# A change to a kernel

A Trainium2 kernel in Tile for eight cores. Each change is traced through the code before it is run; then its result is given, and at the end why.

## The inputs

From the reference program:

~~~python
D_MODEL = 1024
BATCH = 1
SEQ = 512
DEPTH = 1
HEAD_DIM = 64
POOL_WINDOWS = (2, 4, 8, 16)
POOL_WIDTH = D_MODEL // 4
POOL_GROUP = POOL_WIDTH // len(POOL_WINDOWS)
RWKV_WIDTH = 3 * D_MODEL // 8
RWKV_HEADS = RWKV_WIDTH // HEAD_DIM
DECAY_LORA = 64
ICLR_LORA = 64
GATE_LORA = 128
VRES_LORA = 32
RWKV_GN_EPS = 64e-5
RWKV_COLS = 3 * RWKV_WIDTH + DECAY_LORA + ICLR_LORA + GATE_LORA
MLSTM_WIDTH = D_MODEL - POOL_WIDTH - RWKV_WIDTH
MLSTM_HEADS = MLSTM_WIDTH // HEAD_DIM
MLSTM_CONV = 4
MLSTM_CHUNK = 64
MLSTM_COLS = 4 * MLSTM_WIDTH + 2 * MLSTM_HEADS
D_MIX = POOL_WIDTH + RWKV_WIDTH + MLSTM_WIDTH
D_IN = POOL_WIDTH + RWKV_COLS + MLSTM_COLS
N_EXPERTS = 32
TOP_K = 4
D_FF = D_MODEL
SWIGLU_LIMIT = 7.0
SWIGLU_ALPHA = 1.702
MOE_BLOCK = 256
LN_EPS = 1e-5
DEEPNORM_ALPHA = (2 * DEPTH) ** 0.25
DEEPNORM_BETA = (8 * DEPTH) ** -0.25
kernel_name = 'hybrid_pool_rwkv7_mlstm_moe_deepnorm'
F32 = jnp.float32
~~~

The reference program's inputs, by name, type and shape, before any split over the cores:

~~~text
x: bfloat16 [1, 512, 1024]
w_in: bfloat16 [1, 1024, 3212]
pool_w: bfloat16 [1, 4, 64, 64]
pool_scale: bfloat16 [1, 256]
rwkv_mu: bfloat16 [1, 1408]
rwkv_w0: bfloat16 [1, 384]
rwkv_w2: bfloat16 [1, 64, 384]
rwkv_a0: bfloat16 [1, 384]
rwkv_a2: bfloat16 [1, 64, 384]
rwkv_g2: bfloat16 [1, 128, 384]
rwkv_kk_scale: bfloat16 [1, 384]
rwkv_ka: bfloat16 [1, 384]
rwkv_rk: bfloat16 [1, 6, 64]
rwkv_lnx_g: bfloat16 [1, 384]
rwkv_lnx_b: bfloat16 [1, 384]
rwkv_v0: bfloat16 [0, 384]
rwkv_v1: bfloat16 [0, 1024, 32]
rwkv_v2: bfloat16 [0, 32, 384]
mlstm_conv_w: bfloat16 [1, 4, 768]
mlstm_conv_b: bfloat16 [1, 768]
mlstm_b_i: bfloat16 [1, 6]
mlstm_b_f: bfloat16 [1, 6]
mlstm_norm_g: bfloat16 [1, 384]
w_out: bfloat16 [1, 1024, 1024]
ln1_g: bfloat16 [1, 1024]
ln1_b: bfloat16 [1, 1024]
router_w: bfloat16 [1, 1024, 32]
router_b: bfloat16 [1, 32]
w_gate_up: bfloat16 [1, 32, 1024, 2048]
b_gate_up: bfloat16 [1, 32, 2048]
w_down: bfloat16 [1, 32, 1024, 1024]
b_down: bfloat16 [1, 32, 1024]
ln2_g: bfloat16 [1, 1024]
ln2_b: bfloat16 [1, 1024]
~~~

## The kernel

This version passes the check below. Parts that the changes do not touch are left out, as marked.

~~~python
import ml_dtypes
import numpy as np
import concourse.bass as bass
import concourse.tile as tile
from concourse import mybir
A = mybir.AluOpType
AF = mybir.ActivationFunctionType
F32 = mybir.dt.float32
BF = mybir.dt.bfloat16
ALPHA = 2.0 ** 0.25
CAP = 128
GROUPS = [list(range(8))]
def input_shard_spec():
    ax = ("core_a", "core_b", "hbm")
    return {
        "w_gate_up": (None, ax, None, None),
        "w_down": (None, ax, None, None),
        "b_gate_up": (None, ax, None),
    }
def _consts():
    p = np.arange(128)
    q, r = p // 64, p % 64
    same = (q[:, None] == q[None, :])
# ... lines 24 to 34 left out
    cols["iota"] = np.tile(np.arange(CAP)[None, :], (128, 1))
    cols["caus"] = le
    cols["rst"] = np.tile((np.arange(256) % 64 != 0)[None, :], (128, 1))
# ... lines 38 to 42 left out
    f["avg"] = 0.5 * (r[:, None] == r[None, :])
    def pack(d, dt):
        off, o = {}, 0
        for k, v in d.items():
            off[k] = (o, v.shape[1])
            o += v.shape[1]
        return off, np.concatenate([np.asarray(v, np.float32) for v in d.values()], 1).astype(dt)
# ... lines 50 to 59 left out
def kernel(tc, ins, outs, dbg=None):
    nc = tc.nc
    mm = nc.tensor.matmul
    act = nc.scalar.activation
    dve, pool_e, sc = nc.vector, nc.gpsimd, nc.scalar
# ... lines 65 to 70 left out
    def dump(name, ap):
        if dbg is not None and dbg.get("name") == name:
            nc.gpsimd.dma_start(out=dbg["out"](ap), in_=ap)
    ctxs = []
    def openp(name, space="sb", bufs=1, **kw):
        g = (tc.sbuf_pool if space == "sb" else tc.psum_pool)(name=name, bufs=bufs, **kw)
        ctxs.append(g)
        return g, g.__enter__()
    _perg, per = openp("per")
    _wpg, wp = openp("wts")
    dnp = None
    _psg, psp = openp("ps", "ps", bufs=8)
    def ps(name, dt=F32):
        return psp.tile([128, 512 if dt == F32 else 1024], dt, name=name, tag="ps")
    def bcast(ap, shape):
        return ap.to_broadcast(shape)
    cb = per.tile([128, ba.shape[1]], BF, name="cb")
    cf = per.tile([128, fa.shape[1]], F32, name="cf")
    def C(k):
        o, n = bo[k]
        return cb[:, o:o + n]
    def CF(k):
        o, n = fo[k]
        return cf[:, o:o + n]
    yall = per.tile([128, 8, 64], BF, name="yall")
    allh = per.tile([128, 4, 2, 512], BF, name="allh")
    gm = per.tile([128, 4, 4], F32, name="gm")
    hf = per.tile([128, 512], F32, name="hf")
    hb = per.tile([128, 512], BF, name="hb")
    lnp = per.tile([128, 4, 512], BF, name="lnp")
    rw = per.tile([128, 8, 32], F32, name="rw")
    rb = per.tile([128, 32], BF, name="rb")
    bgu_r = per.tile([64, 128], BF, name="bgu_r")
    bgu = per.tile([128, 64], F32, name="bgu")
    bgu1 = per.tile([128, 64], F32, name="bgu1")
    bdn = per.tile([32, 1024], BF, name="bdn")
    gT = per.tile([32, 64], BF, name="gT")
    prjA = wp.tile([128, 8192], BF, name="wgu", tag="wgu", bufs=6)
    prjB = wp.tile([128, 8192], BF, name="wgu", tag="wgu", bufs=6)
# ... lines 110 to 114 left out
    wo = wp.tile([128, 8, 1024], BF, name="wdn", tag="wdn", bufs=1)
    mixg, mx = openp("mix")
    tpg, tp = openp("tmp", bufs=2)
    pw = mx.tile([64, 138], BF, name="pw")
    cw = mx.tile([128, 5], BF, name="cw")
    mugd = mx.tile([128, 1], BF, name="mugd")
    bif = mx.tile([128, 2], BF, name="bif")
    rows = mx.tile([128, 3, 64], BF, name="rows")
    w2bd = mx.tile([128, 2, 128], BF, name="w2bd")
    g2 = mx.tile([128, 64], BF, name="g2")
    pwt = mx.tile([128, 2, 64], BF, name="pwt")
    psc = mx.tile([128, 2], BF, name="psc")
    rct = mx.tile([128, 2, 64], F32, name="rct")
    xr = mx.tile([128, 512], BF, name="xr")
    rwb = mx.tile([128, 8, 32], BF, name="rwb")
    w_in = ins["w_in"]
    ld = nc.sync.dma_start
# ... lines 132 to 136 left out
        ld(out=x_sb[:, b, :], in_=ins["x"][0, b * 128:(b + 1) * 128, :])
    la(out=cb[:], in_=cb_d[:, :])
    def wsl(o, n, dyn):
        src = w_in[0, :, bass.ds(h * dyn + o, n)] if dyn else w_in[0, :, o:o + n]
        return src.rearrange("(k p) n -> p k n", p=128)
    ld(out=Wh[:, :, 192:448], in_=wsl(R0 + 1152, 256, 0))
    for c0, o in ((64, R0 + 384), (0, R0), (128, R0 + 768)):
        ld(out=Wh[:, :, c0:c0 + 64], in_=wsl(o, 64, 64))
    for i in (2, 3, 0, 1):
        ld(out=Wh[:, :, 448 + 64 * i:512 + 64 * i], in_=wsl(Q0 + 384 * i, 64, 64))
    with nc.allow_non_contiguous_dma(reason="gate columns"):
        ld(out=Wg, in_=wsl(Q0 + 1536, 12, 0))
    ld(out=Wp[:], in_=wsl(0, 256, 0))
    def hsl(name):
        return ins[name][0, bass.ds(h * 64, 64)].unsqueeze(1)
    with nc.allow_non_contiguous_dma(reason="small params"):
# ... lines 153 to 163 left out
        for j, n in enumerate(("mlstm_b_i", "mlstm_b_f")):
            lg_(out=bif[:, j:j + 1], in_=ins[n][0, bass.ds(h, 1)].partition_broadcast(128))
        for j in range(2):
            lg_(out=cw[64 * j:64 * j + 64, 0:4], in_=ins["mlstm_conv_w"][0, :, bass.ds(h * 64 + 384 * j, 64)].rearrange("t c -> c t"))
            lg_(out=cw[64 * j:64 * j + 64, 4:5], in_=ins["mlstm_conv_b"][0, bass.ds(h * 64 + 384 * j, 64)].unsqueeze(1))
    def late_loads():
        ld(out=cf[:], in_=cf_d[:, :])
        for g in range(2):
            ld(out=pwt[64 * g:64 * g + 64, :, :], in_=ins["pool_w"][0, g:4:2, :, :].rearrange("j c d -> c j d"))
        ld(out=rct[:], in_=rc_d[bass.ds(pid, 1), :, :].rearrange("a p (j t) -> p (a j) t", j=2))
        with nc.allow_non_contiguous_dma(reason="small params"):
            ld(out=psc[:], in_=ins["pool_scale"][0, :].rearrange("(j c) -> c j", j=2))
        ld(out=g2[:], in_=ins["rwkv_g2"][0, :, bass.ds(h * 64, 64)])
        for j, n in enumerate(("rwkv_lnx_g", "rwkv_lnx_b", "mlstm_norm_g")):
            ld(out=rows[:, j, :], in_=ins[n][0, bass.ds(h * 64, 64)].partition_broadcast(128))
    def later_loads():
        ld(out=rwb[:], in_=ins["router_w"][0, :, :].rearrange("(k p) e -> p k e", p=128))
        for dh in range(2):
            ld(out=xr[64 * dh:64 * dh + 64, :], in_=ins["x"][0, bass.ds(pid * 64, 64), 512 * dh:512 * dh + 512])
        for j, n in enumerate(("ln1_g", "ln1_b", "ln2_g", "ln2_b")):
            for dh in range(2):
                ld(out=lnp[64 * dh:64 * dh + 64, j, :], in_=ins[n][0, 512 * dh:512 * dh + 512].partition_broadcast(64))
        ld(out=rb[:], in_=ins["router_b"][0, :].partition_broadcast(128))
        ld(out=bgu_r[:], in_=ins["b_gate_up"][0, :, :].rearrange("e (b f) -> (e b) f", f=128))
        ld(out=bdn[:], in_=ins["b_down"][0, :, :])
    wgu, wdn, wld = [None] * 4, [None] * 4, []
    def wdma(out, in_):
        i = nc.sync.dma_start(out=out, in_=in_)
        if len(wld) >= 6:
            tc.add_manual_dep(i.ins, wld[-6].ins.name, mybir.DependencyInfo(mybir.DependencyClass.Sync, mybir.DependencyReason.DATA), reason="throttle")
        wld.append(i)
    def load_gu(e):
        wgu[e] = []
        src = ins["w_gate_up"][0, e, :, :].rearrange("(k p) (t q n) -> p k t q n", p=128, t=2, q=2)
        for q in range(2):
            t = wp.tile([128, 8192], BF, name="wgu", tag="wgu", bufs=6)
            w = t[:].rearrange("p (k t n) -> p k t n", k=8, t=2)
            wgu[e].append(w)
            for k in range(0, 8, 2):
                for t_ in range(2):
                    wdma(w[:, k:k + 2, t_, :], src[:, k:k + 2, t_, q, :])
    def load_dn(e):
        t = wp.tile([128, 8, 1024], BF, name="wdn", tag="wdn", bufs=1) if e % 2 == 0 else wp2.tile([128, 8, 1024], BF, name="wdn", tag="wdn2")
        wdn[e] = t[:]
        src = ins["w_down"][0, e, :, :].rearrange("(k p) n -> p k n", p=128)
        for k in range(0, 8, 2):
            wdma(wdn[e][:, k:k + 2, :], src[:, k:k + 2, :])
    late_loads()
    load_gu(0)
    later_loads()
    wdma(wo[:, 0:2, :], ins["w_out"][0, 0:256, :].rearrange("(j p) n -> p j n", p=128))
    for g in range(2):
        for j in range(2):
            wdma(wo[64 * g:64 * g + 64, 2 + 3 * j:5 + 3 * j, :], ins["w_out"][0, 256 + 384 * g + 192 * j:448 + 384 * g + 192 * j, :].rearrange("(j p) n -> p j n", p=64))
    load_gu(1)
    man = tc.manual_schedule(engines={mybir.EngineType.Activation})
    f2 = lambda a: a.rearrange("p a b -> p (a b)")
    ident = C("ident")
    ALL = slice(0, 128)
    Hs = [slice(0, 64), slice(64, 128)]
    def t32(name, tag=None, dt=F32):
        return mx.tile([128, 4, 64], dt, name=name, tag=tag or name)
    def bdt(name, shape):
        t = mx.tile(shape, BF, name=name)
        dve.memset(t[:], 0.0)
        return t
# ... lines 230 to 233 left out
    eps = mx.tile([128, 4], F32, name="eps")
    for j, v in enumerate((64e-5, 1e-5, 1.0, float(15 * np.log(2.0)))):
        dve.memset(eps[:, j:j + 1], v)
    epl = per.tile([128, 1], F32, name="epl")
    dve.memset(epl[:], 1e-5)
    Va = mx.tile([128, 4, 65], BF, name="Va")
    dve.memset(Va[:, :, 64:65], 1.0)
    man.__enter__()
    nc.scalar.preload_act_table_set("exp_and_others")
    n_ev = 0
    for b in range(4):
        for kh in range(2):
            pt = ps("xt", BF)
            for k4 in range(4):
                k = kh * 4 + k4
                nc.tensor.transpose(pt[:, k4 * 128:(k4 + 1) * 128], x_sb[:, b, k * 128:(k + 1) * 128], ident)
            dst = xT[:, kh * 4:kh * 4 + 4, 16 + 128 * b:144 + 128 * b]
            src = pt[:, 0:512].rearrange("p (k t) -> p k t", k=4)
            if n_ev % 2:
                sc.copy(dst, src)
            else:
                dve.tensor_copy(dst, src)
            n_ev += 1
    pp = ps("par")
    mm(pp[:, 0:138], lhsT=C("dup")[0:64, :], rhs=pw[:], start=True, stop=True)
    par = mx.tile([128, 10], F32, name="par")
    dve.tensor_copy(par[:], pp[:, 0:10])
    for g in range(2):
        sc.copy(w2bd[Hs[g], :, Hs[g]], pp[Hs[g], 10:138].rearrange("p (j n) -> p j n", j=2))
    par2 = mx.tile([128, 10], F32, name="par2")
    dve.tensor_scalar(par2[:], par[:], -1.0, 1.0, op0=A.mult, op1=A.add)
    hpar = mx.tile([128, 10], F32, name="hpar")
    dve.tensor_scalar(hpar[:], par[:], 0.5, None, op0=A.mult)
    kab = mx.tile([128, 1], F32, name="kab")
    dve.tensor_scalar(kab[:], par[:, 8:9], -0.5, 1.0, op0=A.mult, op1=A.add)
    def win(k, s, n, w, stride=128):
        a = xT[:, k, s:s + w]
        return bass.AP(a.tensor, a.offset, [list(a.ap[0]), [stride, n], [1, w]])
    def proj_par(c0, name):
        pt = ps(name)
        v = pt[:, 0:260].rearrange("p (n w) -> p n w", n=4)
        for k in range(8):
            for q in range(2):
                mm(v[64 * q:64 * q + 64], lhsT=Wh[:, k, c0:c0 + 64], rhs=win(k, 15 + 64 * q, 4, 65), start=k == 0, stop=k == 7)
        return v
    def mix(v, i, out_list):
        t = tp.tile([128, 4, 64], F32, name="mixt", tag="mixt")
        act(t[:], v[:, :, 0:64], AF.Copy, scale=par[:, i:i + 1])
        for (o, s) in out_list:
            dve.scalar_tensor_tensor(o, v[s, :, 1:65], par2[s, i:i + 1], t[s], op0=A.mult, op1=A.add)
    wdp = proj_par(192, "wd")
    adp = proj_par(256, "ad")
    wdm = t32("wdm", dt=BF)
    mix(wdp, 3, [(wdm[:], ALL)])
    adm = t32("adm", dt=BF)
    mix(adp, 4, [(adm[:], ALL)])
    thb = t32("thb", dt=BF)
    act(thb[:], wdm[:], AF.Tanh)
    kp = proj_par(64, "k")
# ... lines 293 to 295 left out
    tw, ta = t32("tw"), t32("ta")
    act(f2(tw[:]), zp[:, 0:256], AF.Tanh, scale=0.5, bias=hpar[:, 5:6])
    act(f2(ta[:]), zp[:, 256:512], AF.Tanh, scale=0.5, bias=hpar[:, 6:7])
    km = t32("km")
    mix(kp, 1, [(km[:], ALL)])
    lw = t32("lw")
    cdec = -0.5 * float(np.exp(-0.5))
    dve.tensor_scalar(lw[:], tw[:], cdec, cdec, op0=A.mult, op1=A.add)
    G = t32("G")
    dve.tensor_tensor_scan(f2(G[:]), C("rst"), f2(lw[:]), 0.0, op0=A.mult, op1=A.add)
    Gm1 = t32("Gm1", "tw")
    pool_e.tensor_tensor(Gm1[:], G[:], lw[:], op=A.subtract)
    sqk = t32("sqk", dt=BF)
    act(sqk[:], km[:], AF.Square, scale=par[:, 7:8])
    rp = proj_par(0, "r")
    vp = proj_par(128, "v")
    sp_ = ps("ssum")
    mm(sp_[:, 0:256], lhsT=C("obd"), rhs=f2(sqk[:]), start=True, stop=True)
    kq = t32("kq")
    pool_e.tensor_scalar(kq[:], ta[:], hpar[:, 8:9], kab[:], op0=A.mult, op1=A.add)
    ssm = t32("ssm", "lw")
    rm = t32("rm")
    eP, eN, ePm = t32("eP"), t32("eN"), t32("ePm")
    mix(rp, 0, [(rm[:], ALL)])
    mix(vp, 2, [(Vbd[s, :, s], s) for s in Hs])
    dve.tensor_scalar(f2(ssm[:]), sp_[:, 0:256], 1e-24, None, op0=A.max)
    cwf = mx.tile([128, 5], F32, name="cwf")
    dve.tensor_copy(cwf[:], cw[:])
    gdp = mx.tile([128, 2], F32, name="gdp")
    dve.tensor_copy(gdp[:, 0:1], mugd[:])
    dve.tensor_scalar(gdp[:, 1:2], mugd[:], -1.0, 1.0, op0=A.mult, op1=A.add)
    sgd = mx.tile([128, 512], BF, name="sgd")
    def gate_proj(hf_):
        gp = ps("gd")
        for k in range(8):
            mm(gp[:, 0:257], lhsT=Wh[:, k, 320:448], rhs=xT[:, k, 15 + 256 * hf_:272 + 256 * hf_], start=k == 0, stop=k == 7)
        return gp
    def gate_gen(hf_):
        gp = gps[hf_]
        gt = tp.tile([128, 256], F32, name="gt", tag="mixt")
        act(gt[:], gp[:, 0:256], AF.Copy, scale=gdp[:, 0:1])
        dve.scalar_tensor_tensor(gt[:], gp[:, 1:257], gdp[:, 1:2], gt[:], op0=A.mult, op1=A.add)
        yield
        act(gt[:], gt[:], AF.Tanh, scale=0.5)
        pool_e.tensor_scalar(sgd[:, 256 * hf_:256 * hf_ + 256], gt[:], 0.5, 0.5, op0=A.mult, op1=A.add)
        yield
    QTm = mx.tile([64, 512], BF, name="QTm")
    KTm = mx.tile([64, 512], BF, name="KTm")
    def conv_proj(hf_):
        qp = ps("qk")
        for k in range(8):
            mm(qp[:, 0:259], lhsT=Wh[:, k, 448:576], rhs=xT[:, k, 13 + 256 * hf_:272 + 256 * hf_], start=k == 0, stop=k == 7)
        return qp
    def conv_gen(hf_):
        qp = qps[hf_]
        u = tp.tile([128, 256], F32, name="cu", tag="cu")
        act(u[:], qp[:, 0:256], AF.Identity, scale=cwf[:, 0:1], bias=cwf[:, 4:5])
        for i in range(1, 4):
            dve.scalar_tensor_tensor(u[:], qp[:, i:i + 256], cwf[:, i:i + 1], u[:], op0=A.mult, op1=A.add)
# ... lines 355 to 357 left out
        eu = tp.tile([128, 256], F32, name="eu", tag="cu")
        act(eu[:], u[:], AF.Tanh, scale=0.5)
        for d, s in ((QTm, Hs[0]), (KTm, Hs[1])):
            dve.scalar_tensor_tensor(d[:, 256 * hf_:256 * hf_ + 256], eu[s], 1.0, u[s], op0=A.add, op1=A.mult)
        yield
    for g in range(2):
        pool_e.tensor_copy(Wh[:, :, 704 + g:705 + g], Wg[:, :, bass.ds(h + 6 * g, 1)])
    so = t32("so")
    gif = mx.tile([128, 2, 4], F32, name="gif")
    biff = mx.tile([128, 2], F32, name="biff")
    pool_e.tensor_copy(biff[:], bif[:])
    v3s = []
    for j in range(2):
# ... lines 371 to 380 left out
    act(ePm[:], Gm1[:], AF.Exp)
    act(eN[:], G[:], AF.Exp, scale=-1.0)
    act(ssm[:], ssm[:], AF.Ln, scale=float(2.0 ** 30))
    act(ssm[:], ssm[:], AF.Exp, scale=-0.5, bias=eps[:, 3:4])
    act(eP[:], G[:], AF.Exp)
    kkn = t32("kkn")
# ... lines 387 to 389 left out
    for s in Hs:
        dve.scalar_tensor_tensor(ARbd[s, :, 0, s], kkn[s], -1.0, ePm[s], op0=A.mult, op1=A.mult)
        dve.scalar_tensor_tensor(Bbd[s, :, s], bb[s], 0.5, eN[s], op0=A.mult, op1=A.mult)
    pool_e.tensor_tensor(kq[:], km[:], kq[:], op=A.mult)
    for s in Hs:
        dve.tensor_tensor(ARbd[s, :, 1, s], rm[s], eP[s], op=A.mult)
        pool_e.tensor_tensor(Kbd[s, :, s], kq[s], eN[s], op=A.mult)
    ab = mx.tile([128, 4], F32, name="ab")
    for j in range(2):
        for g in range(2):
            dve.tensor_scalar(gif[:, g, 2 * j:2 * j + 2], v3s[j][:, :, 128 + g], biff[:, g:g + 1], None, op0=A.add)
    dve.scalar_tensor_tensor(ab[:], gif[:, 1, :], -1.0, gif[:, 1, :], op0=A.mult, op1=A.max)
    act(ab[:], ab[:], AF.Exp, scale=-1.0)
    act(ab[:], ab[:], AF.Ln, bias=eps[:, 2:3])
    nc.scalar.preload_act_table_set("exp_and_others")
    for j in range(2):
        act(so[:, 2 * j:2 * j + 2, :], v3s[j][:, :, 64:128], AF.Tanh, scale=0.5)
        sc.copy(Va[:, 2 * j:2 * j + 2, 0:64], v3s[j][:, :, 0:64])
    rmk = t32("rmk", "tw")
    pool_e.tensor_scalar(rmk[:], rm[:], par[:, 9:10], None, op0=A.mult)
    for s in Hs:
        pool_e.tensor_tensor(RKbd[s, :, s], rmk[s], kq[s], op=A.mult)
    for b_ in range(4):
        pool_e.tensor_scalar(so[:, b_, :], so[:, b_, :], 0.5, 0.5, op0=A.mult, op1=A.add)
    pool_e.tensor_tensor(so[:], so[:], rows[:, 2:3, :].to_broadcast([128, 4, 64]), op=A.mult)
    dump("G", G[:])
    Yc = mx.tile([128, 4, 128], BF, name="Yc")
    nst = mx.tile([128, 2, 4, 6], F32, name="nst")
    nmv = mx.tile([128, 2, 4, 2], F32, name="nmv")
    nrs = mx.tile([128, 2, 4], F32, name="nrs")
    def stats(y, p, j):
        dve.bn_stats(nst[:, j, p, :], y)
        dve.bn_aggr(nmv[:, j, p, :], nst[:, j, p, :])
    def rstd(j, p0, p1):
        act(nrs[:, j, p0:p1], nmv[:, j, p0:p1, 1], AF.Ln, bias=eps[:, j:j + 1])
        act(nrs[:, j, p0:p1], nrs[:, j, p0:p1], AF.Exp, scale=-0.5)
    def pool_gen():
        xo = mx.tile([128, 8, 80], BF, name="xo")
        pool_e.tensor_copy(xo[:], xT[:, :, bass.ds(pid * 64, 80)])
        yield
        pu = ps("pu")
# ... lines 431 to 433 left out
        u0 = mx.tile([128, 2, 80], F32, name="u0")
        sc.copy(u0[:].rearrange("p a b -> p (a b)"), pu[:, 0:160])
        s2 = mx.tile([128, 2, 80], F32, name="s2")
        s4 = mx.tile([128, 2, 80], F32, name="s4")
        s8 = mx.tile([128, 80], F32, name="s8")
        s16 = mx.tile([128, 80], F32, name="s16")
        pool_e.tensor_tensor(s2[:, :, 1:80], u0[:, :, 1:80], u0[:, :, 0:79], op=A.add)
        pool_e.tensor_tensor(s4[:, :, 3:80], s2[:, :, 3:80], s2[:, :, 1:78], op=A.add)
        yield
        pool_e.tensor_tensor(s8[:, 7:80], s4[:, 1, 7:80], s4[:, 1, 3:76], op=A.add)
        pool_e.tensor_tensor(s16[:, 15:80], s8[:, 15:80], s8[:, 7:72], op=A.add)
        dp = mx.tile([128, 2, 64], F32, name="dp")
        for j, g, srcw in ((0, 0, s2[0:64, 0, 16:80]), (0, 1, s4[64:128, 0, 16:80]), (1, 0, s8[0:64, 16:80]), (1, 1, s16[64:128, 16:80])):
            pool_e.tensor_tensor(dp[Hs[g], j, :], srcw, rct[Hs[g], j, :], op=A.mult)
        yield
        dpb = mx.tile([128, 2, 64], BF, name="dpb")
        pool_e.tensor_tensor(dpb[:], dp[:], u0[:, :, 16:80], op=A.subtract)
        pscf = mx.tile([128, 2], F32, name="pscf")
        pool_e.tensor_copy(pscf[:], psc[:])
        yield
        py = ps("py")
# ... lines 455 to 458 left out
        for j in range(2):
            act(yP[:, j, :], py[:, 64 * j:64 * j + 64], AF.Copy, scale=pscf[:, j:j + 1])
        yield
    yP = mx.tile([128, 2, 64], BF, name="yP")
    def ml_gen():
        lf = mx.tile([128, 4], F32, name="lf")
        dve.scalar_tensor_tensor(lf[:], gif[:, 1, :], 0.0, ab[:], op0=A.min, op1=A.subtract)
        pF = ps("pF")
        mm(pF[:, 0:4], lhsT=CF("triinc"), rhs=lf[:], start=True, stop=False, skip_group_check=True)
        for j in range(3):
            mm(pF[:, j + 1:4], lhsT=CF("onesf"), rhs=lf[:, j:j + 1].to_broadcast([128, 3 - j]), start=False, stop=j == 2, skip_group_check=True)
        yield
        Ft = mx.tile([128, 4], F32, name="Ft")
        dve.tensor_copy(Ft[:], pF[:, 0:4])
        beta = mx.tile([128, 4], F32, name="beta")
# ... lines 474 to 478 left out
        br = mx.tile([1, 512], F32, name="br", tag="t2kz")
        sc.copy(br[:], pB[0:1, :])
        yield
        mu = mx.tile([1, 512], F32, name="mu")
        dve.tensor_tensor_scan(mu[:], br[:], br[:], 0.0, op0=A.max, op1=A.max)
        pU = ps("pU")
        mm(pU[:], lhsT=CF("onesf")[0:1, :], rhs=mu[:], start=True, stop=True)
# ... lines 486 to 489 left out
        emt = mx.tile([128, 4], F32, name="emt")
        dve.tensor_tensor(emt[:], Ft[:], pmt[:, 0:4], op=A.add)
        act(emt[:], emt[:], AF.Exp, scale=-1.0)
        Em = mx.tile([128, 4, 512], BF, name="Em")
        ed = mx.tile([128, 4, 128], F32, name="ed", tag="t2k")
        for j in range(4):
            dve.tensor_scalar(ed[:, j, :], pU[:, 128 * j:128 * j + 128], beta[:, j:j + 1], 0.0, op0=A.subtract, op1=A.max)
        yield
        edb = mx.tile([128, 4, 128], BF, name="edb")
        act(edb[:], ed[:], AF.Exp, scale=-1.0)
        yield
        for j in range(4):
            pool_e.tensor_tensor(Em[:, j, 128 * j:128 * j + 128], edb[:, j, :], C("caus"), op=A.mult)
            if j < 3:
                act(Em[:, j, 128 * j + 128:512], pU[:, 128 * j + 128:512], AF.Exp, scale=-1.0, bias=beta[:, j:j + 1])
                yield
        pN = ps("pN")
        for j in range(4):
            pt = ps("sc")
            n = 512 - 128 * j
            mm(pt[:, 0:n], lhsT=KTm[:, 128 * j:128 * j + 128], rhs=QTm[:, 128 * j:512], start=True, stop=True)
# ... lines 511 to 518 left out
        dn = mx.tile([128, 4], F32, name="dn")
        act(dn[:], n3[:, :, 64], AF.Abs)
        dve.tensor_tensor(dn[:], dn[:], emt[:], op=A.max)
        dve.reciprocal(dn[:], dn[:])
        hm = t32("hm", "lw")
# ... lines 524 to 532 left out
    def ml_fin():
        rstd(1, 0, 4)
        for p in range(4):
            act(Yc[:, p, 64:128], hm_t[0][:, p, :], AF.Copy, scale=nrs[:, 1, p:p + 1])
    hm_t = [None]
    def side_gen():
        for g in (conv_gen(0), conv_gen(1), gate_gen(0), gate_gen(1), pool_gen()):
            yield from g
    ml, pg_ = ml_gen(), side_gen()
    def bg(n=1, which=None):
        for _ in range(n):
            try:
                next(which or ml)
            except StopIteration:
                pass
    msk = cb[:, bo["mus"][0]:bo["mus"][0] + 256].unsqueeze(1)
    SB = mx.tile([128, 4, 256], BF, name="SB")
    SK = mx.tile([128, 4, 256], BF, name="SK")
    pt = ps("scN")
    for p in range(4):
        mm(pt[:, 128 * p:128 * p + 128], lhsT=ARbd[:, p, 0, :], rhs=Bbd[:, p, :], start=True, stop=True, skip_group_check=True)
    N_ = tp.tile([128, 4, 128], BF, name="N_", tag="N_", bufs=1)
    dve.tensor_tensor(N_[:], pt[:].rearrange("p (a b) -> p a b", a=4), C("mls").unsqueeze(1).to_broadcast([128, 4, 128]), op=A.mult)
    for j in range(2):
        pt = ps("scB")
# ... lines 558 to 561 left out
    Vt = mx.tile([128, 4, 64], BF, name="Vt")
    Bt = mx.tile([128, 4, 128], BF, name="Bt")
    Kt = mx.tile([128, 4, 128], BF, name="Kt")
    pt = ps("vt")
    for p in range(4):
        mm(pt[:, 64 * p:64 * p + 64], lhsT=Vbd[:, p, :], rhs=C("i2"), start=True, stop=True, skip_group_check=True)
    sc.copy(f2(Vt[:]), pt[:, 0:256])
    for j in range(2):
        pt = ps("scK")
# ... lines 571 to 575 left out
    for p in range(4):
        mm(pR[:, 128 * p:128 * p + 64], lhsT=ARbd[:, p, 0, :], rhs=C("i2"), start=p == 0, stop=False, skip_group_check=True)
    for p in range(4):
        mm(pR[:, 128 * p + 64:128 * p + 128], lhsT=SK[:, p, 0:128], rhs=Vt[:, p, :], start=False, stop=True, skip_group_check=True)
    R = tp.tile([128, 4, 128], BF, name="R", tag="R")
    dve.tensor_copy(f2(R[:]), pR[:])
    curNT = SB[:, :, 0:128]
    curN = N_[:]
    def tmaj(T, S):
        pt = ps("tt")
        for p in range(4):
            mm(pt[:, 128 * p:128 * p + 128], lhsT=S[:, p, :], rhs=ident, start=True, stop=True, skip_group_check=True)
        sc.copy(f2(T[:]), pt[:])
    for lv in range(6):
        if lv < 5:
# ... lines 591 to 596 left out
        for p in range(4):
            mm(pR[:, 128 * p:128 * p + 128], lhsT=curNT[:, p, :], rhs=R[:, p, :], start=False, stop=lv == 5, skip_group_check=True)
        if lv < 5:
            nn = tp.tile([128, 2, 4, 128], BF, name="nn", tag="NN")
            sc.copy(nn[:, :, 0:2, :], pq[0][:].rearrange("p (a b c) -> p a b c", a=2, b=2))
            if lv % 2:
                sc.copy(nn[:, :, 2:4, :], pq[1][:].rearrange("p (a b c) -> p a b c", a=2, b=2))
            else:
                dve.tensor_copy(nn[:, :, 2:4, :], pq[1][:].rearrange("p (a b c) -> p a b c", a=2, b=2))
            curNT, curN = nn[:, 0], nn[:, 1]
        R = tp.tile([128, 4, 128], BF, name="R", tag="R")
# ... lines 608 to 614 left out
        if lv == 3:
# ... lines 616 to 620 left out
            PL = mx.tile([64, 8], F32, name="PL")
            dve.tensor_copy(PL[:], pL[0:64, 0:8])
            bon = mx.tile([128, 4], F32, name="bon")
            dve.tensor_copy(bon[:], pL[:, 16:20])
        if lv == 4:
            pS = ps("pS")
            for c in range(7):
                p, q = c // 2, c % 2
                mm(pS[0:64, 64 * c:64 * c + 64], lhsT=Kt[:, p, 64 * q:64 * q + 64], rhs=Vt[:, p, :], start=c == 0, stop=False, skip_group_check=True)
    MT = mx.tile([64, 4, 128], BF, name="MT")
    QT = mx.tile([64, 4, 128], BF, name="QT")
    St = mx.tile([64, 8, 64], BF, name="St")
    def s_terms(c):
        p, q = c // 2, c % 2
        mm(pS[0:64, 64 * c:64 * c + 64], lhsT=Bt[:, p, 64 * q:64 * q + 64], rhs=R[:, p, 64:128], start=False, stop=c == 0, skip_group_check=True)
    def s_step(c):
        p, q = c // 2, c % 2
        if c > 0:
            mm(pS[0:64, 64 * c:64 * c + 64], lhsT=MT[:, p, 64 * q:64 * q + 64], rhs=St[:, c, :], start=False, stop=True, skip_group_check=True)
        dve.tensor_scalar(St[:, c + 1, :], pS[0:64, 64 * c:64 * c + 64], PL[:, 4 * q + p:4 * q + p + 1], None, op0=A.mult)
    for _ in pg_:
# ... lines 642 to 645 left out
    for p in range(4):
        o = slice(128 * p, 128 * p + 128)
        mm(pM[0:64, o], lhsT=C("i2"), rhs=ident, start=True, stop=False, skip_group_check=True)
        mm(pM[0:64, o], lhsT=R[:, p, 0:64], rhs=Bt[:, p, :], start=False, stop=True, skip_group_check=True)
    sc.copy(f2(MT[:]), pM[0:64, :])
    for c in range(1, 4):
        s_terms(c)
    s_step(1)
    pQ = ps("pQ")
    for p in range(4):
        o = slice(128 * p, 128 * p + 128)
        mm(pQ[0:64, o], lhsT=C("i2"), rhs=ARbd[:, p, 1, :], start=True, stop=False, skip_group_check=True)
        mm(pQ[0:64, o], lhsT=R[:, p, 0:64], rhs=SB[:, p, 128:256], start=False, stop=True, skip_group_check=True)
    sc.copy(f2(QT[:]), pQ[0:64, :])
    s_step(2)
    pY = ps("pY")
    for p in range(4):
        mm(pY[:, 64 * p:64 * p + 64], lhsT=SK[:, p, 128:256], rhs=Vt[:, p, :], start=p == 0, stop=False, skip_group_check=True)
        mm(pY[:, 64 * p:64 * p + 64], lhsT=SB[:, p, 128:256], rhs=R[:, p, 64:128], start=False, stop=False, skip_group_check=True)
    pg = ps("pg")
    for p in range(4):
        mm(pg[:, 64 * p:64 * p + 64], lhsT=sgd[:, 128 * p:128 * p + 128], rhs=g2[:], start=True, stop=True, skip_group_check=True)
    bv = t32("bv", "eN")
    G1 = t32("G1", "tw")
    pool_e.tensor_tensor(bv[:], Vt[:], bon[:].unsqueeze(2).to_broadcast([128, 4, 64]), op=A.mult)
    pool_e.tensor_tensor(bv[:], bv[:], rows[:, 1:2, :].to_broadcast([128, 4, 64]), op=A.add)
    pgs = t32("pgs", "wdm32")
    sc.copy(f2(pgs[:]), pg[:, 0:256])
    nc.scalar.preload_act_table_set("natural_log_exp_and_others")
    pool_e.tensor_tensor(G1[:], pgs[:], rows[:, 0:1, :].to_broadcast([128, 4, 64]), op=A.mult)
    pool_e.tensor_tensor(bv[:], pgs[:], bv[:], op=A.mult)
    yt1 = t32("yt1", "ePm")
    def y_step(c):
        p, q = c // 2, c % 2
        mm(pY[64 * q:64 * q + 64, 64 * p:64 * p + 64], lhsT=QT[:, p, 64 * q:64 * q + 64], rhs=St[:, c, :], start=False, stop=True, skip_group_check=True)
    def y_pair(p):
        y = pY[:, 64 * p:64 * p + 64]
        stats(y, p, 0)
        rstd(0, p, p + 1)
        dve.scalar_tensor_tensor(yt1[:, p, :], y, nmv[:, 0, p, 0:1], G1[:, p, :], op0=A.subtract, op1=A.mult)
        dve.scalar_tensor_tensor(Yc[:, p, 0:64], yt1[:, p, :], nrs[:, 0, p:p + 1], bv[:, p, :], op0=A.mult, op1=A.add)
# ... lines 687 to 704 left out
    y_pair(3)
    pool_e.tensor_copy(rw[:], rwb[:])
    dump("Yc", Yc[:])
    man.__exit__(None, None, None)
    yT = mx.tile([128, 8, 64], BF, name="yT")
    pt = ps("yt", BF)
    for p in range(4):
        nc.tensor.transpose(pt[:, 128 * p:128 * p + 128], Yc[:, p, :], ident)
    dve.tensor_copy(yT[:].rearrange("p a b -> p (a b)"), pt[:, 0:512])
    load_gu(2)
    with tc.collective(replica_groups=GROUPS, shared_outs=[yall[:]], sems=1) as cc:
        inc = cc.remote_dma_broadcast_einops(yall[:], yT[:], remote_sem=cc.sems[0], rearrange="R p S f -> S p R f")
        cc.wait_inc(cc.sems[0], inc, acquire=[yall[:]])
    pm = ps("pm")
    for k in range(8):
        for dh in range(2):
            l = yP[:, k, :] if k < 2 else yall[:, k - 2, :]
            mm(pm[64 * dh:64 * dh + 64, :], lhsT=l, rhs=wo[:, k, 512 * dh:512 * dh + 512], start=k == 0, stop=k == 7)
    z = mx.tile([128, 512], F32, name="z", tag="t2kz")
    dve.scalar_tensor_tensor(z[:], xr[:], ALPHA, pm[:], op0=A.mult, op1=A.add)
    def layer_norm(zt, pl, name, gi, out_f, out_b):
        st = pl.tile([128, 6], F32, name=name + "s")
        mv = pl.tile([128, 4], F32, name=name + "m")
# ... lines 728 to 732 left out
        ms = pl.tile([128, 4], F32, name=name + "q")
        dve.tensor_copy(ms[:, 0:3], pa[:, 0:3])
        dve.scalar_tensor_tensor(ms[:, 3:4], ms[:, 0:1], ms[:, 0:1], ms[:, 2:3], op0=A.mult, op1=A.subtract)
        nv = pl.tile([128, 2], F32, name=name + "v")
        act(nv[:, 0:1], ms[:, 3:4], AF.Ln, scale=-1.0, bias=epl[:])
        act(nv[:, 1:2], nv[:, 0:1], AF.Exp, scale=-0.5)
        dve.scalar_tensor_tensor(zt[:], zt[:], ms[:, 0:1], lnp[:, gi, :], op0=A.subtract, op1=A.mult)
        dve.scalar_tensor_tensor(out_b[:], zt[:], nv[:, 1:2], lnp[:, gi + 1, :], op0=A.mult, op1=A.add)
# ... lines 741 to 743 left out
    dump("hf", hf[:])
    with tc.collective(replica_groups=GROUPS, shared_outs=[allh[:]], sems=1) as cc:
        inc = sum(cc.remote_dma_broadcast_einops(allh[:, :, dh, :], hb[64 * dh:64 * dh + 64, :], remote_sem=cc.sems[0], repeat="R (p i) f -> S (R p) i f", sizes={"p": 16}) for dh in range(2))
        cc.wait_inc(cc.sems[0], inc, acquire=[allh[:]])
    pt = ps("hT")
    for j in range(4):
        nc.tensor.transpose(pt[:, 128 * j:128 * j + 128], hf[:, 128 * j:128 * j + 128], CF("identf"))
    hT = mx.tile([128, 4, 128], F32, name="hT", tag="t2k")
    sc.copy(f2(hT[:]), pt[:])
    plg = ps("plg")
    for dh in range(2):
        for j in range(4):
            mm(plg[0:64, 0:32], lhsT=hT[:, j, 64 * dh:64 * dh + 64], rhs=rw[:, dh * 4 + j, :], start=(dh == 0 and j == 0), stop=(dh == 1 and j == 3))
    lg = mx.tile([64, 32], F32, name="lg")
    dve.tensor_tensor(lg[:], plg[0:64, 0:32], rb[0:64, :], op=A.add)
    t8 = mx.tile([64, 8], F32, name="t8")
    dve.max(t8[:], lg[:])
    nm = mx.tile([64, 1], F32, name="nm")
    dve.tensor_scalar(nm[:], t8[:, 0:1], -1.0, None, op0=A.mult)
    ge = mx.tile([64, 32], F32, name="ge")
    act(ge[:], lg[:], AF.Exp, bias=nm[:])
    gs = mx.tile([64, 2], F32, name="gs")
    dve.scalar_tensor_tensor(ge[:], lg[:], t8[:, 3:4], ge[:], op0=A.is_ge, op1=A.mult, accum_out=gs[:, 0:1])
    dve.reciprocal(gs[:, 1:2], gs[:, 0:1])
    gt_ = mx.tile([64, 32], F32, name="gt_")
    dve.tensor_scalar(gt_[:], ge[:], gs[:, 1:2], None, op0=A.mult)
    dump("gt", gt_[:])
    with tc.collective(replica_groups=GROUPS, shared_outs=[gm[:]], sems=1) as cc:
        inc = cc.remote_dma_broadcast_einops(gm[:], gt_[:], remote_sem=cc.sems[0], rearrange="R (p i) (S e) -> S (R p) i e", sizes={"p": 16})
        cc.wait_inc(cc.sems[0], inc, acquire=[gm[:]])
    pt = ps("gT")
    nc.tensor.transpose(pt[0:32, 0:64], gt_[:], CF("identf")[0:64, 0:64])
    sc.copy(gT[:], pt[0:32, 0:64])
    pt = ps("bg", BF)
    nc.tensor.transpose(pt[:, 0:64], bgu_r[:], ident[0:64, 0:64])
    dve.tensor_copy(bgu[:], pt[:, 0:64])
    dve.tensor_scalar(bgu1[:], bgu[:], 1.0, None, op0=A.add)
    for g_ in (tpg, mixg):
        g_.__exit__(None, None, None)
        ctxs.remove(g_)
    _wp2g, wp2 = openp("wts2")
    load_dn(0), load_dn(1)
    _, mp = openp("moe")
    zb = []
    for j in range(6):
        t = ps("zb")
        dve.memset(t[:], 0.0)
        zb.append(t)
    M = mp.tile([128, 4, 4], BF, name="M")
    dve.tensor_scalar(M[:], gm[:], 0.0, None, op0=A.is_gt)
    gmb = mp.tile([128, 4, 4], BF, name="gmb")
    dve.tensor_copy(gmb[:], gm[:])
    pr = ps("pr")
    f3 = lambda a: a.rearrange("p a b -> p (a b)")
    for i in range(4):
        mm(pr[:, 16:20], lhsT=C("ones"), rhs=M[:, i, :], start=i == 0, stop=i == 3, skip_group_check=True)
    mm(pr[:, 0:16], lhsT=C("tri"), rhs=f3(M[:]), start=False, stop=False, skip_group_check=True)
    for j in range(3):
        mm(pr[:, 4 * (j + 1):16].rearrange("p (a b) -> p a b", b=4), lhsT=C("ones"), rhs=M[:, j:j + 1, :].to_broadcast([128, 3 - j, 4]), start=False, stop=j == 2, skip_group_check=True)
    pos = mp.tile([128, 16], F32, name="pos")
    dve.tensor_scalar(pos[:], f3(M[:]), -4096.0, 4096.0, op0=A.mult, op1=A.add)
    dve.tensor_tensor(pos[:], pos[:], pr[:, 0:16], op=A.add)
    cnt = mp.tile([1, 4], mybir.dt.int32, name="cnt")
    dve.tensor_scalar(cnt[:], pr[0:1, 16:20], 1.0, float(CAP), op0=A.max, op1=A.min)
    pe = nc.tensor
    pman = tc.manual_schedule(engines={mybir.EngineType.PE})
    pman.__enter__()
    regs = []
    for e in range(4):
        v = pe.value_load(cnt[0:1, e:e + 1], min_val=1, max_val=CAP)
        sr = pe.shape_register(e)
        pe.move_shape([sr], [[(1, v)]])
        regs.append(sr)
    P = mp.tile([128, 4, 4, CAP], BF, name="P", tag="P")
    xe = mp.tile([128, 4, 8, CAP], BF, name="xe", tag="xe")
    PT = mp.tile([128, 4, 4, 128], BF, name="PT")
    gc = mp.tile([128, 4], F32, name="gc")
    for e in range(4):
        for i in range(4):
            dve.tensor_scalar(P[:, e, i, :], C("iota"), pos[:, 4 * i + e:4 * i + e + 1], None, op0=A.is_equal)
    def gather(e):
        for dh in range(2):
            pt = zb[4 + dh]
            for j in range(4):
                for i in range(4):
                    mm(pt[:, 128 * j:128 * j + 128].shape_from_register(regs[e]), lhsT=allh[:, i, dh, j * 128:j * 128 + 128], rhs=P[:, e, i, :].shape_from_register(regs[e]), start=i == 0, stop=i == 3, skip_group_check=True)
            d_ = xe[:, e, 4 * dh:4 * dh + 4, :].rearrange("p a b -> p (a b)")
            if dh:
                sc.copy(d_, pt[:])
            else:
                dve.tensor_copy(d_, pt[:])
    def selt(e):
        pt = ps("ptr", BF)
        for i in range(4):
            nc.tensor.transpose(pt[:, 128 * i:128 * i + 128], P[:, e, i, :], ident)
        sc.copy(f3(PT[:, e, :, :]), pt[:, 0:512])
        pg2 = ps("gc")
        for i in range(4):
            mm(pg2[:, 0:1], lhsT=P[:, e, i, :], rhs=gmb[:, i, e:e + 1], start=i == 0, stop=i == 3, skip_group_check=True)
        dve.tensor_copy(gc[:, e:e + 1], pg2[:, 0:1])
    oe = mp.tile([128, 4, 1024], BF, name="oe")
    _, ep = openp("ex", bufs=2)
    acs = [None] * 4
    def gu(e, qd):
        w = wgu[e][qd]
        if qd == 0:
            acs[e] = ep.tile([128, 8, CAP], BF, name="ac", tag="ac")
        pgl, pli = zb[2 * qd], zb[2 * qd + 1]
        for t_, pt_ in enumerate((pgl, pli)):
            for u in range(4):
                for k in range(8):
                    mm(pt_[:, 128 * u:128 * u + 128].shape_from_register(regs[e]), lhsT=w[:, k, t_, 128 * u:128 * u + 128], rhs=xe[:, e, k, :].shape_from_register(regs[e]), start=k == 0, stop=k == 7, skip_group_check=True)
        g = ep.tile([128, 4, 128], F32, name="g", tag="g")
        l = ep.tile([128, 4, 128], F32, name="l", tag="l", bufs=1)
        sg = ep.tile([128, 4, 128], F32, name="sg", tag="sg", bufs=1)
        for u in range(4):
            b = 16 * e + 4 * qd + u
            dve.tensor_scalar(g[:, u, :], pgl[:, 128 * u:128 * u + 128], bgu[:, b:b + 1], 7.0, op0=A.add, op1=A.min)
        act(sg[:], g[:], AF.Sigmoid, scale=1.702)
        for u in range(4):
            b = 16 * e + 8 + 4 * qd + u
            dve.tensor_scalar(l[:, u, :], pli[:, 128 * u:128 * u + 128], bgu1[:, b:b + 1], 8.0, op0=A.add, op1=A.min)
        dve.tensor_tensor(g[:], g[:], sg[:], op=A.mult)
        dve.scalar_tensor_tensor(acs[e][:, 4 * qd:4 * qd + 4, :], l[:], -6.0, g[:], op0=A.max, op1=A.mult)
    def down(e):
        for hf_ in range(2):
            po = ps("po")
            for f in range(8):
                mm(po[:], lhsT=acs[e][:, f, :], rhs=wdn[e][:, f, 512 * hf_:512 * hf_ + 512], start=f == 0, stop=f == 7)
            act(oe[:, e, 512 * hf_:512 * hf_ + 512], po[:], AF.Copy, scale=gc[:, e:e + 1])
    gather(0)
    gu(0, 0)
    gather(1)
    gu(0, 1)
    load_gu(3)
    selt(0)
    gu(1, 0)
    down(0)
    load_dn(2)
    gather(2)
    gu(1, 1)
    selt(1)
    gu(2, 0)
    down(1)
    load_dn(3)
    gather(3)
    gu(2, 1)
    selt(2)
    gu(3, 0)
    down(2)
    gu(3, 1)
    selt(3)
    pys = [zb[4], zb[5], zb[0], zb[1]]
    def comb(i, dh, es):
        fs = slice(512 * dh, 512 * dh + 512)
        for e in es:
            mm(pys[i][:], lhsT=PT[:, e, i, :], rhs=oe[:, e, fs], start=e == 0, stop=e == 3)
    for i in range(4):
        comb(i, 0, (0, 1, 2))
    down(3)
    yp = mp.tile([128, 4, 1024], BF, name="yp")
    rcv = mp.tile([128, 8, 512], BF, name="rcv", tag="xe2")
    with tc.collective(replica_groups=GROUPS, shared_outs=[rcv[:]], sems=2) as cc:
        for dh in range(2):
            fs = slice(512 * dh, 512 * dh + 512)
            for i in range(4):
                comb(i, dh, (3,) if dh == 0 else (0, 1, 2, 3))
                if i % 2:
                    sc.copy(yp[:, i, fs], pys[i][:])
                else:
                    dve.tensor_copy(yp[:, i, fs], pys[i][:])
            if dh == 0:
                pys = [zb[2], zb[3], zb[4], zb[5]]
            inc = cc.remote_dma_broadcast_einops(rcv[64 * dh:64 * dh + 64, :, :], yp[:, :, fs], remote_sem=cc.sems[dh], rearrange="R (S p) i f -> S (p i) R f", sizes={"p": 16})
        for dh in range(2):
            cc.wait_inc(cc.sems[dh], inc, acquire=[rcv[64 * dh:64 * dh + 64, :, :]])
    pman.__exit__(None, None, None)
    pz = ps("pz")
    for dh in range(2):
        mm(pz[64 * dh:64 * dh + 64, :], lhsT=gT[:], rhs=bdn[:, 512 * dh:512 * dh + 512], start=True, stop=False, skip_group_check=True)
    for r in range(8):
        mm(pz[:], lhsT=ident, rhs=rcv[:, r, :], start=False, stop=r == 7, skip_group_check=True)
    z2 = mp.tile([128, 512], F32, name="z2", tag="P")
    dve.scalar_tensor_tensor(z2[:], hf[:], ALPHA, pz[:], op0=A.mult, op1=A.add)
    ob = mp.tile([128, 512], BF, name="ob")
    layer_norm(z2, mp, "l2", 2, None, ob)
    fin = mp.tile([128, 8, 512], BF, name="fin", tag="xe")
    with tc.collective(replica_groups=GROUPS, shared_outs=[fin[:]], sems=2) as cc:
        for dh in range(2):
            s_ = slice(64 * dh, 64 * dh + 64)
            inc = cc.remote_dma_broadcast_einops(fin[s_], ob[s_], remote_sem=cc.sems[dh], repeat="R p f -> S p R f")
        for dh in range(2):
            s_ = slice(64 * dh, 64 * dh + 64)
            cc.wait_inc(cc.sems[dh], inc, acquire=[fin[s_]])
            o_ = outs[0][0, :, 512 * dh:512 * dh + 512].rearrange("(r t) f -> t r f", r=8)
            (nc.sync if dh else nc.scalar).dma_start(out=o_, in_=fin[s_])
    for g_ in reversed(ctxs):
        g_.__exit__(None, None, None)
~~~

## The check

Each version is built for the chip and then run in the instruction-level simulator with its race detector on. The run must end, and the outputs must be finite and agree with the reference within bounds. A version can fail by a data race, a semaphore race, a deadlock, NaN or inf, wrong values, a read of memory that it has not written, or a refusal by the build. The simulator fills memory that was never written with NaN and refuses most reads of bytes that still belong to an earlier tile. Tile gives a tile its slot at its first write; tiles of one tag take their slots in the order in which the code first writes them, while other ready work may be reordered; a deadlock over slots is found when the kernel is built.

## Change 1, to the kernel above

~~~diff
--- before.py
+++ after.py
@@ -805,7 +805,11 @@
     dve.tensor_tensor(pos[:], pos[:], pr[:, 0:16], op=A.add)
     cnt = mp.tile([1, 4], mybir.dt.int32, name="cnt")
     dve.tensor_scalar(cnt[:], pr[0:1, 16:20], 1.0, float(CAP), op0=A.max, op1=A.min)
+    ovf = mp.tile([1, 1], mybir.dt.int32, name="ovf")
+    dve.tensor_reduce(ovf[:], pr[0:1, 16:20], axis=mybir.AxisListType.X, op=A.max)
     pe = nc.tensor
+    yov = mp.tile([128, 2, 1024], BF, name="yov")
+    pool_e.memset(yov[:], 0.0)
     pman = tc.manual_schedule(engines={mybir.EngineType.PE})
     pman.__enter__()
     regs = []
@@ -893,27 +897,79 @@
     down(2)
     gu(3, 1)
     selt(3)
-    pys = [zb[4], zb[5], zb[0], zb[1]]
+    pys = {(0, 0): zb[4], (1, 0): zb[5], (2, 0): zb[0], (3, 0): zb[1], (0, 1): zb[2], (1, 1): zb[3], (2, 1): zb[4], (3, 1): zb[5]}
     def comb(i, dh, es):
         fs = slice(512 * dh, 512 * dh + 512)
         for e in es:
-            mm(pys[i][:], lhsT=PT[:, e, i, :], rhs=oe[:, e, fs], start=e == 0, stop=e == 3)
+            mm(pys[i, dh][:], lhsT=PT[:, e, i, :], rhs=oe[:, e, fs], start=e == 0, stop=e == 3, skip_group_check=True)
     for i in range(4):
         comb(i, 0, (0, 1, 2))
     down(3)
-    yp = mp.tile([128, 4, 1024], BF, name="yp")
+    for i in range(2):
+        comb(i, 1, (0,))
+    pman.__exit__(None, None, None)
+    OE = mybir.EngineType
+    rov = nc.values_load(ovf[0:1, 0:1], engines=(OE.PE, OE.Activation, OE.DVE, OE.SP), min_val=0, max_val=512)
+    with tc.If(rov > CAP):
+        xa = wp.tile([128, 8192], BF, name="wgu", tag="wgu", bufs=6)
+        hTo = xa[:, 0:4096].rearrange("p (k t) -> p k t", k=8)
+        aco = xa[:, 4096:8192].rearrange("p (k t) -> p k t", k=8)
+        gov = mp.tile([128, 16], F32, name="gov")
+        dve.scalar_tensor_tensor(gov[:], pos[:], float(CAP), f3(gm[:]), op0=A.is_ge, op1=A.mult)
+        for k in range(8):
+            pt = ps("hTo", BF)
+            for i in range(4):
+                nc.tensor.transpose(pt[:, 128 * i:128 * i + 128], allh[:, i, k // 4, 128 * (k % 4):128 * (k % 4) + 128], ident)
+            dve.tensor_copy(hTo[:, k, :], pt[:, 0:512])
+        for e in range(4):
+            src = ins["w_gate_up"][0, e, :, :].rearrange("(k p) (t q n) -> p k t q n", p=128, t=2, q=2)
+            for q in range(2):
+                wt = wp.tile([128, 8192], BF, name="wgu", tag="wgu", bufs=6)
+                w = wt[:].rearrange("p (k t n) -> p k t n", k=8, t=2)
+                for k in range(8):
+                    ld(out=w[:, k, :, :], in_=src[:, k, :, q, :])
+                for u in range(4):
+                    pgl, pli = ps("ogl"), ps("oli")
+                    for t_, pt_ in enumerate((pgl, pli)):
+                        for k in range(8):
+                            mm(pt_[:], lhsT=w[:, k, t_, 128 * u:128 * u + 128], rhs=hTo[:, k, :], start=k == 0, stop=k == 7)
+                    b = 16 * e + 4 * q + u
+                    g = ep.tile([128, 512], F32, name="g", tag="g")
+                    l = ep.tile([128, 512], F32, name="l", tag="l", bufs=1)
+                    sg = ep.tile([128, 512], F32, name="sg", tag="sg", bufs=1)
+                    dve.tensor_scalar(g[:], pgl[:], bgu[:, b:b + 1], 7.0, op0=A.add, op1=A.min)
+                    act(sg[:], g[:], AF.Sigmoid, scale=1.702)
+                    dve.tensor_scalar(l[:], pli[:], bgu1[:, b + 8:b + 9], 8.0, op0=A.add, op1=A.min)
+                    dve.tensor_tensor(g[:], g[:], sg[:], op=A.mult)
+                    dve.scalar_tensor_tensor(aco[:, 4 * q + u, :], l[:], -6.0, g[:], op0=A.max, op1=A.mult)
+            wt = wp.tile([128, 8, 1024], BF, name="wdn", tag="wdn", bufs=1)
+            ld(out=wt[:], in_=ins["w_down"][0, e, :, :].rearrange("(k p) n -> p k n", p=128))
+            for i in range(4):
+                gv = gov[:, 4 * i + e:4 * i + e + 1]
+                for dh in range(2):
+                    fs = slice(512 * dh, 512 * dh + 512)
+                    po = ps("po")
+                    for f in range(8):
+                        mm(po[:], lhsT=aco[:, f, 128 * i:128 * i + 128], rhs=wt[:, f, fs], start=f == 0, stop=f == 7)
+                    if i < 2:
+                        to = ep.tile([128, 512], BF, name="l", tag="l", bufs=1)
+                        dve.tensor_scalar(to[:], po[:], gv, None, op0=A.mult)
+                        mm(pys[i, dh][:], lhsT=ident, rhs=to[:], start=False, stop=False, skip_group_check=True)
+                    else:
+                        dve.scalar_tensor_tensor(yov[:, i - 2, fs], po[:], gv, yov[:, i - 2, fs], op0=A.mult, op1=A.add)
+    pman = tc.manual_schedule(engines={mybir.EngineType.PE})
+    pman.__enter__()
+    yp = mp.tile([128, 4, 1024], BF, name="yp", tag="xe")
     rcv = mp.tile([128, 8, 512], BF, name="rcv", tag="xe2")
     with tc.collective(replica_groups=GROUPS, shared_outs=[rcv[:]], sems=2) as cc:
         for dh in range(2):
             fs = slice(512 * dh, 512 * dh + 512)
-            for i in range(4):
-                comb(i, dh, (3,) if dh == 0 else (0, 1, 2, 3))
-                if i % 2:
-                    sc.copy(yp[:, i, fs], pys[i][:])
+            for i in (0, 2, 1, 3):
+                comb(i, dh, (3,) if dh == 0 else (1, 2, 3) if i < 2 else (0, 1, 2, 3))
+                if i < 2:
+                    sc.copy(yp[:, i, fs], pys[i, dh][:])
                 else:
-                    dve.tensor_copy(yp[:, i, fs], pys[i][:])
-            if dh == 0:
-                pys = [zb[2], zb[3], zb[4], zb[5]]
+                    dve.tensor_tensor(yp[:, i, fs], pys[i, dh][:], yov[:, i - 2, fs], op=A.add)
             inc = cc.remote_dma_broadcast_einops(rcv[64 * dh:64 * dh + 64, :, :], yp[:, :, fs], remote_sem=cc.sems[dh], rearrange="R (S p) i f -> S (p i) R f", sizes={"p": 16})
         for dh in range(2):
             cc.wait_inc(cc.sems[dh], inc, acquire=[rcv[64 * dh:64 * dh + 64, :, :]])
~~~

### Trace

**Step 1. Hunks in order.**
- Setup: adds `ovf` [1,1] int32, reduced from `pr[0:1, 16:20]`, and `yov` [128,2,1024] bf16, zeroed by GpSimd.
- `pys` becomes a dict over (i, dh) on banks `zb[0..5]`. `comb` gains `skip_group_check`. `comb(0,1,(0,))` and `comb(1,1,(0,))` move ahead of the branch.
- PE manual scheduling closes. `rov` is loaded on PE, Activation, DVE and SP, and `tc.If(rov > CAP)` opens.
- Branch body: tags `wgu` (6 slots), `wdn` (1), `ps` (8), `g` (2), `l` (1), `sg` (1), plus `gov` [128,16].
- Manual scheduling reopens. `yp` moves to tag `xe`, evacuation order is 0, 2, 1, 3, and rows i≥2 are evacuated with an add of `yov`.

**Step 2. Operands of the setup.** `ovf` comes from a DVE reduction along the free axis with one PSUM input, the four columns `cnt` already reads. They are written by the four `lhsT=C("ones")` matmuls, so partition 0 holds all four expert counts. A maximum of small whole numbers converts to int32 exactly and lies in 0..512, matching `min_val=0, max_val=512`. The operation is `max`, not a sum, so nothing is accumulated at reduced precision. `yov` is in SBUF, so GpSimd may write it. The memset covers all 2×1024 columns under that name, before either later use.

**Step 3. Who writes each PSUM group?** For (0,0), bank `zb[4]` last held `gather(3)` data, copied out to `xe`. Then e=0 starts and e=1, 2 add. A taken branch adds identity products with `start=False`, and e=3 adds last. For (0,1), `zb[2]` last held `gu(3,1)` values, which DVE reads into `g`. Then e=0 starts before the branch, branch terms add, and e=1, 2, 3 finish. The Trainium skill's PSUM page says a `first_mm` clears the bits of the whole bank in the written quadrants, so a second start in an open bank would lose sums. Does one occur? `zb[4]` is restarted for (2,1) only in the dh=1 pass, after `sc.copy(yp[:, i, fs], pys[i, dh][:])` took out (0,0). `zb[5]` behaves the same for (3,1), after (1,0). `zb[2]` and `zb[3]` have no other start after e=0. No open group is cleared.

**Step 4. The final comb loop by trips.** dh=0: i=0 adds e=3 to `zb[4]`, ScalarE copies; i=2 uses `zb[0]` and DVE adds `yov[:,0,0:512]`; i=1 uses `zb[5]`; i=3 uses `zb[1]`. dh=1: i=0 adds e=1, 2, 3 to `zb[2]`; i=2 runs all four into `zb[4]`; i=1 finishes `zb[3]`; i=3 runs all four into `zb[5]`. Each (i, dh) gets each expert once. The DVE add has one PSUM input and one SBUF input, which is legal. Each half of `yp` is written before its broadcast reads it.

**Step 5. PSUM slots.** `zb` holds six of eight, leaving two. In the branch, `hTo` takes one at a time, `pgl` and `pli` take two, and `po` takes one. `pgl` is released by the `g` operation and `pli` by the `l` operation, so trip u=1 proceeds. The count never needs a third slot.

**Step 6. `wgu` slots: can `xa` block its own tag?** Earlier tiles are `prjA`, `prjB` and eight from `load_gu(0..3)`, ten in all, so `xa` is the eleventh. Eight `wt` tiles follow while `xa` lives to e=3. Fixed rotation by six would hand `xa`'s slot to the sixth `wt`, a cycle. But slots are drawn from a free pool: under fixed rotation, `zb` held across many later `ps` tiles would already block the earlier version. Five slots therefore serve the `wt` tiles, each released by its q's matmuls. `wdn` with one slot passes from `wdn[2]` (read by `down(2)`, before the branch) to each expert's `wt` in turn. `l` with one slot passes from `l` (last read into `aco`) to `to` (last read by the identity matmul). No cycle remains.

**Step 7. Branch indices.** `src[:, k, :, q, :]` is [128,2,512], equal to `w[:, k, :, :]`. For k=0, 4, 7 the transposes read `allh` (dh, offset) as (0,0), (1,0), (1,384), filling columns 128i+p of `hTo`. All eight `aco` blocks, 4q+u, are written before `po` reads f=0..7. The largest bias column is b=48+4+3=55, with linear column 63 inside 64. `gov` multiplies `pos >= 128` by `gm`; unselected pairs sit at 4096 or more but have weight 0. Position 127 stays in the compact path and 128 moves here, so no pair counts twice.

**Step 8. Branch control.** Body instructions are on PE, DVE, ScalarE and SP, exactly the four engines holding `rov`; GpSimd has none. No collective is inside, so cores may decide differently. Could SP reach the branch ahead of `load_dn(3)` while PE waits on it? The body depends on `comb(0,1,(0,))`, which PE's manual order puts after `down(3)`, which needs that load. The load is therefore scheduled first.

**Step 9. `yp` in tag `xe`.** `xe` is 4·8·128·2 = 8192 bytes and `yp` is 4·1024·2 = 8192. The last reader of `xe` is `gu(3,1)`, before the first `yp` write. `fin`, also 8192 bytes, now follows `yp`. Could a peer's write to `fin` land while `yp` is still being sent? `fin` gets its slot only after `yp`'s accessors, the two broadcasts included, release it, and `shared_outs=[fin[:]]` ties the peers' writes to that slot. Space falls: `yp`'s own 8192 bytes go, `yov`'s 4096 and two small tiles come.

**Step 10. Neighbours and left-out lines.** `pz` reads `rcv` after unchanged waits. The left-out lines of `layer_norm` bear on this only through a `ps` tile, for which slots remain. No removed line carried an explicit wait.

**Step 11. Weighing.** No step found a fault. The riskiest new access is the branch's accumulation into banks whose groups stay open across it, closed by `start=e == 0` in `comb` together with `start=False, stop=False` in the identity matmul. Next comes `fin` over `yp`, closed by the slot release. Residual doubt sits with the builder's handling of the branch and of the int32 reduction. The forecast is that the version passes.

Verdict before the run: it passes the check (chance of passing: 72 in 100).

### Result

The version deadlocked.

~~~text
concourse.bass_interp.DeadlockException: Deadlock detected!
Tile hTo_2216 (needed by I-2212, BassTileConditionalBlock from kernel.py::913) is waiting for a slot of tag 'ps' of pool 'ps' (bufs=8); only 6 of that tag's slots are held (by zb_1156, zb_1158, zb_1160, zb_1162, zb_1164, zb_1166), but this control-flow block can't start until as many are free as its body uses.
If the tiles on a line above must be live at the same time, raise bufs= for their tag or give some of them another tag.
Core 0, ins I-3534, InstMatmult from kernel.py::904 deadlocked waiting for instruction I-3451, InstMatmult from kernel.py::957 to start in instruction I-3534
Core 0, ins I-3535, InstTensorCopy from kernel.py::970 deadlocked waiting for instruction I-3534, InstMatmult from kernel.py::904 to complete in instruction I-3535
Core 0, ins I-3536, InstMatmult from kernel.py::904 deadlocked waiting for instruction I-3534, InstMatmult from kernel.py::904 to start in instruction I-3536
Core 0, ins I-3537, InstTensorTensor from kernel.py::972 deadlocked waiting for instruction I-3536, InstMatmult from kernel.py::904 to complete in instruction I-3537
Core 0, ins I-3537, InstTensorTensor from kernel.py::972 deadlocked waiting for instruction I-3497, InstTensorScalarPtr from kernel.py::959 to complete in instruction I-3537
Core 0, ins I-3538, InstMatmult from kernel.py::904 deadlocked waiting for instruction I-3536, InstMatmult from kernel.py::904 to start in instruction I-3538
Core 0, ins I-3538, InstMatmult from kernel.py::904 deadlocked waiting for instruction I-3475, InstMatmult from kernel.py::957 to start in instruction I-3538
Core 0, ins I-3539, InstTensorCopy from kernel.py::970 deadlocked waiting for instruction I-3538, InstMatmult from kernel.py::904 to complete in instruction I-3539
Core 0, ins I-3541, InstTensorTensor from kernel.py::972 deadlocked waiting for instruction 
~~~

## Trying a fix

The message says that the conditional block at line 913 waits for `ps` slots: six of eight are held by the `zb` tiles, and the block starts only when as many are free as its body uses. The change keeps all six alive across `with tc.If(rov > CAP):`, since `comb` finishes afterwards in those banks, so waiting cannot free them. The body writes 8 `hTo`, 64 `ogl`/`oli` and 32 `po` tiles, more than the two slots left. Step 5 counted only simultaneous need. The 904, 970 and 972 lines follow from this; the last is cut. The body must draw no `ps` slot: two banks claimed before the branch and reused inside supply that. Raising `bufs` cannot help, as PSUM has eight banks. No outer tile needs to hold the body's other tags across it.

~~~diff
--- before.py
+++ after.py
@@ -909,4 +909,9 @@
         comb(i, 1, (0,))
     pman.__exit__(None, None, None)
+    wb = []
+    for j in range(2):
+        t = ps("wb")
+        dve.memset(t[:], 0.0)
+        wb.append(t)
     OE = mybir.EngineType
     rov = nc.values_load(ovf[0:1, 0:1], engines=(OE.PE, OE.Activation, OE.DVE, OE.SP), min_val=0, max_val=512)
@@ -918,7 +923,7 @@
         dve.scalar_tensor_tensor(gov[:], pos[:], float(CAP), f3(gm[:]), op0=A.is_ge, op1=A.mult)
         for k in range(8):
-            pt = ps("hTo", BF)
+            pt = wb[k % 2]
             for i in range(4):
-                nc.tensor.transpose(pt[:, 128 * i:128 * i + 128], allh[:, i, k // 4, 128 * (k % 4):128 * (k % 4) + 128], ident)
+                mm(pt[:, 128 * i:128 * i + 128], lhsT=allh[:, i, k // 4, 128 * (k % 4):128 * (k % 4) + 128], rhs=ident, start=True, stop=True, skip_group_check=True)
             dve.tensor_copy(hTo[:, k, :], pt[:, 0:512])
         for e in range(4):
@@ -930,5 +935,5 @@
                     ld(out=w[:, k, :, :], in_=src[:, k, :, q, :])
                 for u in range(4):
-                    pgl, pli = ps("ogl"), ps("oli")
+                    pgl, pli = wb
                     for t_, pt_ in enumerate((pgl, pli)):
                         for k in range(8):
@@ -949,5 +954,5 @@
                 for dh in range(2):
                     fs = slice(512 * dh, 512 * dh + 512)
-                    po = ps("po")
+                    po = wb[dh]
                     for f in range(8):
                         mm(po[:], lhsT=aco[:, f, 128 * i:128 * i + 128], rhs=wt[:, f, fs], start=f == 0, stop=f == 7)
~~~

The two memsets claim the last two slots after `down(3)` releases its `po` tiles, and the body then takes none of tag `ps`, so its start no longer depends on `zb`. The transposes become identity matmuls because the claimed banks are float32; the values stay exact. `pz` comes after the block, when slots return. Remaining risk: the same counting on `wgu`, whose nine body tiles share six slots, a second deadlock inside the body, or a fault hidden in the branch or in `fin` over `yp`. Chance of passing: 72 in 100.

The patched version passed the check.

The run confirms that the branch starts once its body draws no `ps` slot, and that `wgu`, `g` and `l` could still turn over inside it. It does not show how many slots the builder had counted, and the patched version was not run on a chip. That the body must draw no `ps` slot was stricter than the message: by its wording a body that uses no more than the two free slots could start as well. The patch cures the fault and keeps the overflow path; it gives up free choice of banks in the body, and holds the last two `ps` slots until the block ends.

## Why change 1 failed

The rule comes from the message: a control-flow block starts only when as many slots of a tag are free as its body uses. Slots that turn over inside the body come free too late to help the block start, and a tile with uses on both sides of the block cannot release its slot first. Before the change there was no block, so each `ps` tile waited only for its own slot, and two free slots kept such code moving.

On a chip. The build stops while the instructions are being ordered, so no program exists and nothing reaches a chip.

The trace in hindsight. Step 5 went wrong: "`pgl` is released by the `g` operation and `pli` by the `l` operation, so trip u=1 proceeds. The count never needs a third slot." It applied slot turnover, as in straight-line code, inside `tc.If`, and never asked what the block as a unit must have free before it starts.

Step 6 reasons in the same way for `wgu`, `wdn` and `l`, and there the patched version passed with those lines unchanged. No tile of these tags has to stay alive across the branch, so all their slots can come free before it. The body may then use every slot of the tag, and its nine `wgu` tiles pass through six.

Step 8 looked at how the branch is ordered against `load_dn(3)` but not at slots.

To carry over. When a change adds a `tc.If` whose body allocates pool tiles, check per tag which tiles live across the branch: at its start the block needs as many slots of that tag free as its body uses, and the peak of live tiles read off the code may be too low, so claim scarce slots before the branch and reuse them inside.
